# A change to a kernel

A Trainium2 kernel in raw Bass for eight cores. Each change is traced through the code before it is run; then its result is given, and at the end why.

## The inputs

From the reference program:

~~~python
D_MODEL = 1024
BATCH = 1
SEQ = 512
DEPTH = 1
HEAD_DIM = 64
ATTN_SCALE = HEAD_DIM ** -0.5
NSA_HEADS = 8
NSA_KV = 2
NSA_REP = NSA_HEADS // NSA_KV
NSA_WIDTH = NSA_HEADS * HEAD_DIM
CMP_LEN = 32
CMP_STRIDE = 16
CMP_HIDDEN = 256
SEL_LEN = 64
SEL_TOPN = 8
NSA_WINDOW = 512
SWA_HEADS = 8
SWA_KV = 2
SWA_REP = SWA_HEADS // SWA_KV
SWA_WIDTH = SWA_HEADS * HEAD_DIM
SWA_WINDOW = 128
Q_BLOCK = 128
D_FF = 2816
FFN_RES = 0.5
RMS_EPS = 1e-6
NEG_INF = -1e30
SEL_BONUS = 1e4
IN_SIZES = (NSA_WIDTH, 2 * NSA_KV * HEAD_DIM, 2 * NSA_KV * HEAD_DIM, 2 * NSA_KV * HEAD_DIM,
            3 * NSA_HEADS, SWA_WIDTH, 2 * SWA_KV * HEAD_DIM, 2 * D_MODEL)
IN_WIDTH = NSA_WIDTH + 6 * NSA_KV * HEAD_DIM + 3 * NSA_HEADS + SWA_WIDTH + 2 * SWA_KV * HEAD_DIM + 2 * D_MODEL
kernel_name = "hybrid_nsa_swa_sink_macaron_adaln"
_drawn_inputs = setup_inputs
def setup_inputs(seed: int = 0) -> dict:
    key = jax.random.key(seed)
    ks = jax.random.split(key, 25)
    L, D = DEPTH, D_MODEL
    def nrm(k, shape, scale):
        return jax.random.normal(k, shape, jnp.float32) * scale
    return {
        "x": nrm(ks[0], (BATCH, SEQ, D), 1.0),
        "c": nrm(ks[1], (BATCH, D), 1.0),
        "w_ada": nrm(ks[2], (L, D, 9 * D), D ** -0.5),
        "b_ada": nrm(ks[3], (L, 9 * D), 0.01),
        "g_ffn1": 1.0 + nrm(ks[4], (L, D), 0.02),
        "w1_gate": nrm(ks[5], (L, D, D_FF), D ** -0.5),
        "w1_up": nrm(ks[6], (L, D, D_FF), D ** -0.5),
        "w1_down": nrm(ks[7], (L, D_FF, D), D_FF ** -0.5),
        "g_mix": 1.0 + nrm(ks[8], (L, D), 0.02),
        "w_in": nrm(ks[9], (L, D, IN_WIDTH), D ** -0.5),
        "cmp_pos_k": nrm(ks[10], (L, CMP_LEN, HEAD_DIM), 0.1),
        "cmp_w1_k": nrm(ks[11], (L, CMP_LEN, HEAD_DIM, CMP_HIDDEN), (CMP_LEN * HEAD_DIM) ** -0.5),
        "cmp_w2_k": nrm(ks[12], (L, CMP_HIDDEN, HEAD_DIM), CMP_HIDDEN ** -0.5),
        "cmp_pos_v": nrm(ks[13], (L, CMP_LEN, HEAD_DIM), 0.1),
        "cmp_w1_v": nrm(ks[14], (L, CMP_LEN, HEAD_DIM, CMP_HIDDEN), (CMP_LEN * HEAD_DIM) ** -0.5),
        "cmp_w2_v": nrm(ks[15], (L, CMP_HIDDEN, HEAD_DIM), CMP_HIDDEN ** -0.5),
        "sinks": nrm(ks[16], (L, SWA_KV, SWA_REP), 1.0),
        "w_up_a": nrm(ks[17], (L, NSA_WIDTH, D), NSA_WIDTH ** -0.5),
        "w_up_b": nrm(ks[18], (L, SWA_WIDTH, D), SWA_WIDTH ** -0.5),
        "w_out": nrm(ks[19], (L, D, D), D ** -0.5),
        "g_ffn2": 1.0 + nrm(ks[20], (L, D), 0.02),
        "w2_gate": nrm(ks[21], (L, D, D_FF), D ** -0.5),
        "w2_up": nrm(ks[22], (L, D, D_FF), D ** -0.5),
        "w2_down": nrm(ks[23], (L, D_FF, D), D_FF ** -0.5),
        "g_final": 1.0 + nrm(ks[24], (D,), 0.02),
    }
def setup_inputs(seed=0):
    import zlib
    import numpy as np
    out = dict(_drawn_inputs(seed))
    spreads = {}
    factors = {'b_ada': 4.536,
     'g_ffn1': 6.8,
     'g_mix': 7.871,
     'cmp_pos_k': 8.0,
     'cmp_pos_v': 33.032,
     'g_ffn2': 7.691,
     'g_final': 8.091,
     'sinks': 8.0}
    for name, (base, spread) in spreads.items():
        noise = np.random.default_rng([zlib.crc32(name.encode()), seed]).standard_normal(out[name].shape)
        drawn = base * np.exp(spread * noise) if base else spread * noise
        out[name] = __import__('jax').numpy.asarray(drawn.astype(out[name].dtype))
    for name, factor in factors.items():
        out[name] = (out[name] * factor).astype(out[name].dtype)
    return out
~~~

## The kernel

This version passes the check below. Parts that the changes do not touch are left out, as marked.

~~~python
import math
from contextlib import ExitStack
import numpy as np
import concourse.bass as bass
from concourse import mybir
F32 = mybir.dt.float32
F32R = mybir.dt.float32r
I32 = mybir.dt.int32
ALU = mybir.AluOpType
ACT = mybir.ActivationFunctionType
AX = mybir.AxisListType
CORES = 8
P = 128
D = 1024
DT = D // P
T = 512
QT = T // P
# ... lines 18 to 20 left out
FT = FF // P
GROUPS = FT // 2
DH = 64
HEADS = 8
# ... lines 25 to 27 left out
CMP_LEN, CMP_STRIDE = 32, 16
NCB = T // CMP_STRIDE
# ... lines 30 to 36 left out
HALF = D // 2
X_TILES = 2
HT = T // 2
V_G, V_SLOPE, V_SINK, V_FLAG = 72, 104, 108, 112
V_END = 113
B_ALL, B_SWA, B_CMP = 0, T, T + 2 * P
# ... lines 43 to 51 stand in the diff
CHUNKS = -(-FF // CH)
chunk_width = lambda c: min(CH, FF - c * CH)
SLOT = 2048
# ... lines 55 to 64 left out
STREAM = Q + [n for both in zip(CW1["k"], CW1["v"]) for n in both] + GM[0] + GM[1] + UP[0] + UP[1] + OUT + GU[0]
# ... lines 66 to 77 left out
def counter():
    n = [0]
    def step(by=1):
# ... lines 81 to 83 left out
def split_terms(hi_a, lo_a, hi_b, lo_b):
    return ((hi_a, hi_b), (lo_a, hi_b), (hi_a, lo_b))
def allocate(nc, ctx):
# ... lines 87 to 89 left out
    def at(name, shape, dt, kb):
        return nc.alloc_sbuf_tensor_at(name, shape, dt, offset=base + int(kb * 1024))
# ... lines 92 to 96 left out
    k.at, k.sem = at, sem
    k.bank = [ctx.enter_context(nc.psum_tensor(f"bank{i}", [P, 512], F32)) for i in range(8)]
    k.hT = at("hT", [P, DT, T], F32, 0)
    k.uh = at("u_hi", [P, DT, T], F32R, 16)
    k.ul = at("u_lo", [P, DT, T], F32R, 32)
    k.vec = at("vec", [P, V_END], F32, 48)
    k.mod_raw = at("mod_raw", [P, 72], F32, 48.5)
    k.mod = at("mod", [P, 72], F32, 48.875)
    k.gain = at("gain", [P, 3, DT], F32, 49.25)
    k.gate = at("gate", [P, 3, DT], F32, 49.375)
    k.stat = at("stat", [P, 4, QT], F32, 49.5)
    k.rstd = at("rstd", [P, QT], F32, 49.5625)
    k.ones = at("ones", [P, 1], F32, 49.625)
    k.half = at("minus_half_mean", [P, 1], F32, 50.125)
    k.warm = at("table_warmer", [P, 1], F32, 49.6875)
# ... lines 112 to 117 left out
    k.idF = at("identF", [P, P], F32, 50.5)
    k.cw2 = at("cmp_w2", [P, 2, 2, DH], F32, 51)
    k.cpos = at("cmp_pos", [P, 2, CMP_LEN // 2], F32, 52)
    k.wgn = at("w_nsa_gates", [P, DT, 3 * HEADS], F32, 52.25)
    k.tab = at("distance_tables", [P, B_END], F32, 53.25)
    def parts(name, shape, raw_kb, hi_kb):
# ... lines 124 to 131 stand in the diff
    k.sil = at("f1_sil", [P, 2, T], F32, 122)
# ... lines 133 to 139 stand in the diff
    k.vraw = at("v_w_raw", [P, DT, 3 * P], F32, 170)
    k.vlo = at("v_w_lo", [P, DT, 3 * P], F32R, 170)
# ... lines 142 to 148 stand in the diff
            "kb": at("kT_sliding", [P, 2 * P], F32, 4)}
    k.v = at("values", [P, QT, 3, P], F32, 5)
    k.blk = at("cmp_blocks", [P, 2, CMP_LEN // 2, KV, NCB], F32, 142)
# ... lines 152 to 166 left out
    k.sq = at("own_squares", [P, DT, OWN], F32, 16)
    k.xn = at("own_xn", [P, DT, OWN], F32, 18)
# ... lines 169 to 176 left out
def norm_buffers(k, n, sq, total, xn, u32, ss, bc):
    s, at = Record(), k.at
    s.sq = at(f"sq{n}", [P, 4, T], F32, sq)
    s.sum = at(f"sq_sum{n}", [P, T], F32, total)
    s.xn = [at(f"xn{n}_{j}", [P, T], F32, kb) for j, kb in enumerate(xn)]
    s.u32 = [at(f"u32_{n}_{j}", [P, T], F32, kb) for j, kb in enumerate(u32)]
    s.s_sq, s.s_sum, s.s_sqmm, s.s_chain = (k.sem(f"n{n}_{x}") for x in ("sq", "sum", "sqmm", "chain"))
    s.s_rstd, s.s_bc, s.s_xn = (k.sem(f"n{n}_{x}") for x in ("rstd", "bc", "xn"))
    s.s_uh, s.s_u32, s.s_ul = (k.sem(f"n{n}_{x}") for x in ("uh", "u32", "ul"))
    s.ss, s.bc = [k.bank[i] for i in ss], [k.bank[i] for i in bc]
    return s
def tokens_of(half):
    return slice(0, T) if half is None else slice(half * HT, (half + 1) * HT)
def norm_scalar_square(k, s, act, t, half=None):
    if t >= 4:
        act.wait_ge(s.s_sum, (half or 0) * (DT - 2) + max(1, t - 4))
    cols = tokens_of(half)
    k.nc.scalar.activation(s.sq[:, t % 4, cols], k.hT[:, t, cols], ACT.Square).then_inc(s.s_sq, 1)
def norm_sum(k, s, eng, builder, t, half=None):
    eng.wait_ge(s.s_sq, (half or 0) * DT + t + 1)
    if t > 1 or half:
        eng.wait_ge(s.s_sum, (half or 0) * (DT - 2) + t - 1)
    cols = tokens_of(half)
    builder.tensor_tensor(s.sum[:, cols], s.sq[:, 0, cols] if t == 1 else s.sum[:, cols], s.sq[:, t % 4, cols],
                          ALU.add).then_inc(s.s_sum, 1)
def norm_tensor_sums(k, s, pe, half=None):
    cols, h = tokens_of(half), half or 0
    for first, squares in ((True, s.sum[:, cols]), (False, s.sq[:, (DT - 1) % 4, cols])):
# ... lines 205 to 212 left out
def norm_tensor_broadcast(k, s, pe, half=None):
    cols, h = tokens_of(half), half or 0
    pe.wait_ge(s.s_rstd, h + 1)
    for q in range((cols.stop - cols.start) // P):
        rstd = k.rstd[:, cols.start // P + q:cols.start // P + q + 1]
        mm = k.nc.tensor.matmul(s.bc[h][:, q * P:(q + 1) * P], rstd.to_broadcast([P, P]), k.idF[:, :],
                                start=True, stop=True)
    mm.then_inc(s.s_bc, 1)
def vector_rsqrt(k, dve, chain, total, rstd, done, before=0):
    parts, cols = rstd.shape
    v, i, half, y = (k.stat[0:parts, j, 0:cols] for j in range(4))
    V = k.nc.vector
# ... lines 225 to 235 left out
    for step in range(3):
# ... lines 237 to 245 left out
def norm_xn(k, s, eng, builder, rms, t, half=None):
    if t >= 3:
        eng.wait_ge(s.s_u32, (half or 0) * DT + t - 2)
    cols = tokens_of(half)
    builder.tensor_tensor(s.xn[t % 3][:, cols], k.hT[:, t, cols], rms, ALU.mult).then_inc(s.s_xn, 1)
def norm_low(k, s, eng, builder, t, half=None):
    eng.wait_ge(s.s_u32, (half or 0) * DT + t + 1)
    cols = tokens_of(half)
    builder.tensor_tensor(k.ul[:, t, cols], s.u32[t % 3][:, cols], k.uh[:, t, cols].bitcast(F32), ALU.subtract)\
        .then_inc(s.s_ul, 1)
def norm_scalar_modulate(k, s, act, A, B, t, half=None):
    cols, h = tokens_of(half), half or 0
    act.wait_ge(s.s_xn, h * DT + t + 1)
    k.nc.scalar.activation(k.uh[:, t, cols], s.xn[t % 3][:, cols], ACT.Identity, bias=B[:, t:t + 1],
                           scale=A[:, t:t + 1]).then_inc(s.s_uh, 1)
    if t >= 3:
        act.wait_ge(s.s_ul, h * DT + t - 2)
    k.nc.scalar.activation(s.u32[t % 3][:, cols], s.xn[t % 3][:, cols], ACT.Identity, bias=B[:, t:t + 1],
                           scale=A[:, t:t + 1]).then_inc(s.s_u32, 1)
def split_hi(k, act, hi, raw, done):
    k.nc.scalar.activation(hi, raw, ACT.Copy).then_inc(done, 1)
def split_lo(builder, lo, raw, hi, done):
    builder.tensor_tensor(lo, raw, hi.bitcast(F32), ALU.subtract).then_inc(done, 1)
def build(nc, a):
    with ExitStack() as ctx:
# ... lines 271 to 288 stand in the diff
        s_used = S("slot_used")
        s_k, s_k_out, s_v, s_v_out = S("k_projected"), S("k_copied"), S("v_projected"), S("v_copied")
# ... lines 291 to 325 left out
            pe.wait_ge(s_slot[PLACE[i]], 16 * loads)
        GLAST = GROUPS - 1
# ... lines 328 to 348 stand in the diff
                order.append((b, p))
                turned[b, p] = len(order)
# ... lines 351 to 359 left out
        def scores_bank(b, p):
# ... lines 361 to 364 left out
            return bank[g if b == "kb" else 2 + g][:, pr * w:(pr + 1) * w]
        with nc.Block() as block:
# ... lines 367 to 421 stand in the diff
                    if g == 2:
# ... lines 423 to 429 stand in the diff
                    elif g == 4:
# ... lines 431 to 438 stand in the diff
                        sp.wait_ge(s_used, FREED_BY[i])
                    elif j == 0:
                        sp.wait_ge(s_up[1], GROUPS)
                    elif j == 2:
                        sp.wait_ge(s_dn_mm, DT * GLAST)
# ... lines 444 to 452 left out
                    elif j == 12:
                        sp.wait_ge(s_k, KTS)
                        sp.wait_ge(s_v, QT)
                    sp.dma_start(k.slot[j][:, :], a.stream[i]).then_inc(s_slot[j], 16)
                sp.wait_ge(s_h3, 3)
                sp.dma_start(a.out.rearrange("(t p) n -> p t n", p=P), k.out[:, :, :]).then_inc(s_store, 16)
                sp.wait_ge(s_store, 16)
# ... lines 460 to 475 stand in the diff
                    norm_sum(k, n2, pool, G, t, 1)
                pool.wait_ge(s_bank, DT * GROUPS + DT)
                G.tensor_copy(k.ho[:, :, :], k.hT[:, :, OWN0:T]).then_inc(s_ho, 1)
                for t in range(DT):
                    pool.wait_ge(n2.s_u32, DT + t + 1)
                    G.tensor_copy(k.uo[:, t], n2.u32[t % 3][:, OWN0:T]).then_inc(s_uo, 1)
                wide = lambda x: x.unsqueeze(2).to_broadcast([P, DT, OWN])
                pool.wait_ge(s_h2, 2)
                G.tensor_tensor(k.hg[:, :, :], k.ho[:, :, :], wide(k.gain[:, 2]), ALU.mult).then_inc(n3.s_u, 1)
                pool.wait_ge(s_h3, 2)
                G.tensor_tensor(k.hg[:, :, :], k.ho[:, :, :], wide(k.vec[:, V_G + 3 * DT:V_G + 4 * DT]), ALU.mult)\
                    .then_inc(n4.s_u, 1)
            @block.scalar
# ... lines 489 to 510 stand in the diff
                    if g >= 1:
                        act.wait_ge(s_hid[s], g)
                    A.activation(k.sil[:, s], gu_bank(g, s, 0)[:, :], ACT.Silu).then_inc(s_sil[s], 1)
# ... lines 514 to 545 stand in the diff
                act.wait_ge(s_ada_used, len(ADA_ORDER))
                split_hi(k, act, k.vhi[:, :, :], k.vraw[:, :, :], s_v_hi)
                def square2(half, t):
                    act.wait_ge(s_bank, DT * (GLAST + half) + t + 1)
# ... lines 550 to 621 left out
                exps("kb")
# ... lines 623 to 643 left out
                def own_squares(o, h_done):
                    for h in range(2):
                        act.wait_ge(h_done, h + 1)
                        tiles = slice(h * QT, (h + 1) * QT)
# ... lines 648 to 650 left out
                for c in range(CHUNKS):
# ... lines 652 to 658 left out
                    A.activation(k.hidT2[:, c % 2, 0:n].rearrange("p f i -> p (f i)"), bank[4 + c % 2][:, 0:n * OWN],
                                 ACT.Copy).then_inc(s_hT2_out, 1)
                rows_out(STREAM[-1], s_d2_out)
                own_squares(n4, s_h3)
            @block.vector
# ... lines 664 to 689 stand in the diff
                def hidden(g, s):
                    dve.wait_ge(s_sil[s], g + 1)
                    dve.wait_ge(s_up[s], g + 1)
                    V.tensor_tensor(k.hid[:, s], k.sil[:, s], gu_bank(g, s, 1)[:, :], ALU.mult)\
                        .then_inc(s_hid[s], 1)
                def hidden_lo(g, s):
                    dve.wait_ge(s_hid_hi[s], g + 1)
                    x = g % 2 * 2 + s
                    V.tensor_tensor(k.hidl[:, x], k.hid[:, s], k.hidh[:, x].bitcast(F32), ALU.subtract)\
                        .then_inc(s_hid_lo[s], 1)
                def add_down(g, m):
                    dve.wait_ge(s_dn_mm, g * DT + m + 1)
# ... lines 702 to 758 stand in the diff
                            dve.wait_ge(s_k_hi, i + 1)
                            split_lo(V, k.klo[:, i], k.kraw[:, i], k.khi[:, i], s_k_lo)
                        dve.wait_ge(s_ada_used, len(ADA_ORDER))
                        V.tensor_tensor(k.mod[:, 3 * DT:], k.mod_raw[:, 3 * DT:], k.vec[:, 3 * DT:9 * DT], ALU.add)\
                            .then_inc(s_mod, 1)
                        dve.wait_ge(s_mod, 3)
# ... lines 765 to 915 left out
                for h in range(2):
                    tiles = slice(h * QT, (h + 1) * QT)
# ... lines 918 to 933 left out
            def _(pe):
                M = nc.tensor.matmul
                def gate_up(g, s, kts, parts=(0, 1)):
                    _, hi, lo = gu_parts(g, s)
                    for part in parts:
                        out = gu_bank(g, s, part)[:, :]
                        for kt in kts:
                            for j, (w, x) in enumerate(split_terms(hi[:, part, kt], lo[:, part, kt],
                                                                   k.uh[:, kt], k.ul[:, kt])):
                                mm = M(out, w, x, start=(kt == 0 and j == 0), stop=(kt == DT - 1 and j == 2))
# ... lines 944 to 958 stand in the diff
                            for j, (l, r) in enumerate(split_terms(hi[:, s, w], lo[:, s, w], k.hidh[:, x], k.hidl[:, x])):
                                mm = M(bank[4 + m % 4][:, :], l, r, start=(s == 0 and j == 0), stop=(s == 1 and j == 2))
                        mm.then_inc(s_dn_mm, 1)
                def down_last(half, m):
                    _, hi, lo = k.dn_last
# ... lines 964 to 970 left out
                    elif u >= len(LAST_BANKS):
                        pe.wait_ge(s_bank, GLAST * DT + u - len(LAST_BANKS) + 1)
                    for s in range(2):
                        x = GLAST % 2 * 2 + s
                        for j, (l, r) in enumerate(split_terms(hi[:, s, w], lo[:, s, w], k.hidh[:, x, cols],
                                                               k.hidl[:, x, cols])):
# ... lines 977 to 1004 stand in the diff
                for m in range(DT):
                    if m == 2:
# ... lines 1007 to 1043 left out
                def both_halves(out, x, w, n, first, last):
                    for h in range(2):
                        mm = M(out[h * OWN:(h + 1) * OWN, 0:n], x, w[:, h * n:(h + 1) * n], start=first, stop=last,
                               skip_group_check=True)
# ... lines 1048 to 1247 left out
    return np.concatenate([every, slide, cmp_], axis=1).astype(np.float32), (t >= CMP_LEN - 1).astype(np.float32)
def kernel(**inputs):
# ... lines 1250 to 1254 left out
    at = {"qn": 0, "kc": 512, "vc": 640, "ks": 768, "vs": 896, "kw": 1024, "vw": 1152, "gn": 1280, "qs": 1304,
          "kb": 1816, "vb": 1944, "ga": 2072, "gb": 2072 + D}
    tiles = lambda w: w.reshape(-1, P, w.shape[-1])
    part = lambda name, n: w_in[:, at[name]:at[name] + n]
# ... lines 1259 to 1267 left out
    put(Q, tiles(np.concatenate([part("qn", HEADS * DH)[:, head_order], part("qs", HEADS * DH)[:, head_order]],
                                axis=1)))
# ... lines 1270 to 1277 left out
    gate_order = (np.arange(2)[:, None, None] * 3 + np.arange(3)[None, :, None]
                  + np.arange(PAIRS)[None, None, :] * 6).reshape(-1)
    by_output = lambda w: w.reshape(DT, P, FT, P).transpose(2, 1, 0, 3)
# ... lines 1281 to 1287 stand in the diff
        wgn=tiles(part("gn", 3 * HEADS)[:, gate_order]).transpose(1, 0, 2),
        cw2=np.stack([x[n][0].reshape(2, P, DH).transpose(1, 0, 2) for n in ("cmp_w2_k", "cmp_w2_v")], axis=1),
        cpos=np.stack([x[n][0].reshape(CMP_LEN // 2, P).T for n in ("cmp_pos_k", "cmp_pos_v")], axis=1),
        stream=np.stack([blocks[n] for n in STREAM]), ident=np.eye(P, dtype=np.float32))
    shared = {n: np.ascontiguousarray(v) for n, v in shared.items()}
    vec = [cols(x["b_ada"][0])] + [cols(x[n].reshape(D)) for n in ("g_ffn1", "g_mix", "g_ffn2", "g_final")]
    vec += [halves(np.asarray(SLOPES, np.float32)), halves(x["sinks"].reshape(HEADS))]
    cores = []
# ... lines 1296 to 1309 stand in the diff
    r = run(nc, [{f"in_{n}": v for n, v in core.items()} for core in cores], core_ids=list(range(CORES)))
    return np.concatenate([np.ascontiguousarray(r.results[core]["out_T"].T) for core in range(CORES)], axis=0)[None]
~~~

## The check

Each version is built for the chip and then run in the instruction-level simulator with its race detector on. The run must end, and the outputs must be finite and agree with the reference within bounds. A version can fail by a data race, a semaphore race, a deadlock, NaN or inf, wrong values, a read of memory that it has not written, or a refusal by the build. The simulator fills memory that was never written with NaN and refuses most reads of bytes that still belong to an earlier tile.

## Change 1, to the kernel above

~~~diff
--- before.py
+++ after.py
@@ -43,9 +43,14 @@
 B_END = B_CMP + NCB
 ADA_ORDER = [c * DT + t for t in range(DT) for c in (0, 1)] + list(range(2 * DT, 9 * DT))
 ADA_RING = 4
-ADA_FIRST = 16
-ADA_EXTRA = 8
+ADA_EXTRA = 4
+ADA_BUFS = ADA_RING + ADA_EXTRA
+ADA_GATE = 3 * DT
 ADA_PER_GROUP = 6
+FIRST = 4
+FIRST_W = FIRST * 2 * P
+SLICES = 5
+WARM = 12
 K_TILES = ["kc", "vc", "ks", "kw", "kb"]
 KTS = len(K_TILES)
 CH = 512
@@ -124,8 +129,9 @@
         return (at(f"f1_raw_{name}", shape, F32, raw_kb), at(f"f1_hi_{name}", shape, F32R, hi_kb),
                 at(f"f1_lo_{name}", shape, F32R, raw_kb))
     k.gu = parts("gu", [P, 2, 2, DT, P], 58, 74)
-    k.gu_early = [parts(f"gu_early{s}", [P, 2, DT, P], kb, kb + 8) for s, kb in enumerate((150, 182))]
+    k.first = parts("first", [P, SLICES, FIRST, 2, P], 150, 170)
     k.dn = parts("dn", [P, 2, D], 90, 98)
+    k.dn_early = parts("dn_early", [P, 2, D], 150, 158)
     k.dn_last = parts("dn_last", [P, 2, D], 58, 66)
     k.hidh = at("f1_hid_hi", [P, 4, T], F32R, 106)
     k.hidl = at("f1_hid_lo", [P, 4, T], F32R, 114)
@@ -133,7 +139,9 @@
     k.hid = at("f1_hid", [P, 2, T], F32, 126)
     k.ada = at("ada_ring", [P, ADA_RING, D], F32, 130)
     k.cbc = at("c_broadcast", [P, D], F32, 146)
-    k.ada_extra = [at(f"ada_extra{j}", [P, D], F32, kb) for j, kb in enumerate((166, 170, 174, 178, 118, 122, 126, 198))]
+    k.ada_extra = [at(f"ada_extra{j}", [P, D], F32, kb) for j, kb in enumerate((190, 194, 198, 202))]
+    k.c_row = at("c_row", [1, D], F32, 112)
+    k.ones_row = at("ones_row", [1, P], F32, 116)
     k.kraw = at("k_w_raw", [P, KTS, DT, P], F32, 150)
     k.klo = at("k_w_lo", [P, KTS, DT, P], F32R, 150)
     k.khi = at("k_w_hi", [P, KTS, DT, P], F32R, 182)
@@ -142,7 +150,8 @@
     k.vhi = at("v_w_hi", [P, DT, 3 * P], F32R, 130)
     k.uo = at("u_own", [P, DT, OWN], F32, 202)
     k.ho = at("h_own", [P, DT, OWN], F32, 204)
-    k.norm1 = norm_buffers(k, 1, sq=90, total=98, xn=(106, 108, 110), u32=(112, 114, 116), ss=(4,), bc=(5,))
+    k.sq1 = at("sq1", [P, 4, T], F32, 90)
+    k.y1 = [at(f"y1_{j}", [P, T], F32, kb) for j, kb in enumerate((106, 108, 110))]
     k.rms1 = at("rms1_broadcast", [P, T], F32, 100)
     k.norm2 = norm_buffers(k, 2, sq=142, total=122, xn=(124, 126, 128), u32=(110, 112, 118), ss=(2, 6), bc=(3, 7))
     k.kT = {"ks": at("kT_selected", [P, T], F32, 0), "kw": at("kT_window", [P, T], F32, 2),
@@ -271,18 +280,24 @@
         k = allocate(nc, ctx)
         S = k.sem
         bank = k.bank
-        n1, n2 = k.norm1, k.norm2
+        n2 = k.norm2
         s_vec, s_c, s_consts, s_idf, s_ones = S("vec_in"), S("c_in"), S("consts_in"), S("identity_in"), S("ones_set")
         s_x = [S(f"x_in{part}") for part in range(DT // X_TILES)]
         s_csil = S("c_silu")
-        s_ada_raw = [S(f"ada_in{j}") for j in range(ADA_RING + ADA_EXTRA)]
+        s_ada_raw = [S(f"ada_in{j}") for j in range(ADA_BUFS)]
         s_ada_used, s_rms1 = S("ada_used"), S("rms1_copied")
+        s_c_spread = S("c_spread")
+        s_sq1, s_ss1, s_chain1, s_rstd1, s_bc1 = (S(f"n1_{x}") for x in ("sq", "sums", "chain", "rstd", "bc"))
+        s_y1, s_uh1, s_ul1 = (S(f"n1_{x}") for x in ("y", "uh", "ul"))
+        s_slice_in = [S(f"first_in{j}") for j in range(SLICES)]
+        s_slice_hi, s_slice_lo, s_step = S("first_hi"), S("first_lo"), S("first_step")
+        bank_ss1, bank_bc1 = bank[7], bank[6]
         s_mod1, s_mod = S("mod1_ready"), S("mod_ready")
         pair = lambda name: [S(f"f1_{name}{s}") for s in range(2)]
         s_raw_gu, s_gu_hi, s_gu_lo = pair("gu_in"), pair("gu_hi"), pair("gu_lo")
         s_gate, s_up, s_sil = pair("gate"), pair("up"), pair("silu")
         s_hid, s_hid_hi, s_hid_lo = pair("hid"), pair("hid_hi"), pair("hid_lo")
-        s_raw_dn = pair("dn_in")
+        s_raw_dn, s_raw_dn1 = pair("dn_in"), pair("dn_early_in")
         s_dn_hi, s_dn_lo, s_dn_mm, s_bank = S("f1_dn_hi"), S("f1_dn_lo"), S("f1_down"), S("f1_down_bank_free")
         s_kv_in, s_k_hi, s_k_lo, s_v_hi, s_v_lo = S("kv_w_in"), S("k_w_hi"), S("k_w_lo"), S("v_w_hi"), S("v_w_lo")
         s_slot = [S(f"slot_in{j}") for j in range(SLOTS)]
@@ -328,21 +343,19 @@
         row_halves = [slice(h * HALF // 2, (h + 1) * HALF // 2) for h in range(2)]
         LAST_BANKS = (4, 5, 6, 7, 0, 1)
         V_BANK = (2, 3, 7, 5)
-        early = ADA_FIRST + 4
-        ada_of_group = [[early], list(range(early + 1, 3 * DT))]
-        ada_of_group += [list(range(i, i + ADA_PER_GROUP)) for i in range(3 * DT, len(ADA_ORDER), ADA_PER_GROUP)]
+        ada_of_group = [[], [], list(range(ADA_GATE, ADA_GATE + ADA_PER_GROUP))]
+        ada_of_group += [list(range(i, i + ADA_PER_GROUP))
+                         for i in range(ADA_GATE + ADA_PER_GROUP, len(ADA_ORDER), ADA_PER_GROUP)]
         ada_of_group += [[] for _ in range(GROUPS - len(ada_of_group))]
-        def ada_buffer(i):
-            first = ADA_RING + ADA_EXTRA
-            j = i if i < first else (i - first) % ADA_RING
-            return j, 1 + (i - first) // ADA_RING if i >= first else 0
         def ada_weights(i):
-            j, _ = ada_buffer(i)
+            j = i % ADA_BUFS
             return k.ada[:, j] if j < ADA_RING else k.ada_extra[j - ADA_RING][:, :]
         def gu_parts(g, s):
-            return [x[:, :] for x in k.gu_early[s]] if g == 1 else [x[:, s] for x in k.gu]
+            return [x[:, s] for x in k.gu]
+        def dn_parts(g):
+            return k.dn_last if g == GLAST else k.dn_early if g == 1 else k.dn
         def gu_bank(g, s, part):
-            return bank[6 + part if (g, s) == (1, 0) else part * 2 + s]
+            return bank[(4 if g == 1 else 0) + part * 2 + s]
         turned, order = {}, []
         for b in BR:
             for p in range(PAIRS):
@@ -367,55 +380,54 @@
             @block.sync
             def _(sp):
                 def load_ada(i):
-                    j, before = ada_buffer(i)
-                    if before:
-                        last = max(x for x in range(i) if ada_buffer(x)[0] == j)
-                        sp.wait_ge(s_ada_used, last + 1)
-                    sp.dma_start(ada_weights(i), a.w_ada[ADA_ORDER[i]]).then_inc(s_ada_raw[j], 16)
+                    if i >= ADA_BUFS:
+                        sp.wait_ge(s_ada_used, i - ADA_BUFS + 1)
+                    sp.dma_start(ada_weights(i), a.w_ada[ADA_ORDER[i]]).then_inc(s_ada_raw[i % ADA_BUFS], 16)
+                def load_slice(kt):
+                    if kt >= SLICES:
+                        sp.wait_ge(s_step, kt - SLICES + 1)
+                    sp.dma_start(k.first[0][:, kt % SLICES].rearrange("p f c n -> p (f c n)"), a.gu_first[kt])\
+                        .then_inc(s_slice_in[kt % SLICES], 16)
                 def load_gu(g, s):
-                    if g == 1:
-                        sp.wait_ge(s_gu_lo[s], 1)
-                    elif g == 2:
-                        sp.wait_ge(s_up[s], 1)
-                        sp.wait_ge(s_gu_lo[s], 2)
-                    elif g >= 1:
+                    if g >= 3:
                         sp.wait_ge(s_up[s], g)
-                    sp.dma_start(gu_parts(g, s)[0], a.gu1[g * 2 + s]).then_inc(s_raw_gu[s], 16)
+                    sp.dma_start(gu_parts(g, s)[0], a.gu1[g * 2 + s - FIRST]).then_inc(s_raw_gu[s], 16)
                 def load_dn(g):
-                    last = g == GLAST
-                    if last:
+                    if g == GLAST:
                         sp.wait_ge(s_up[0], GROUPS)
                         sp.wait_ge(s_dn_hi, 2 * g)
-                    elif g >= 1:
+                    elif g == 0:
+                        sp.wait_ge(s_ss1, DT)
+                    elif g == 1:
+                        sp.wait_ge(s_up[1], 2)
+                    elif g == 2:
+                        sp.wait_ge(s_dn_mm, DT)
+                    else:
                         sp.wait_ge(s_dn_mm, DT * g)
                     for s in range(2):
-                        sp.dma_start((k.dn_last if last else k.dn)[0][:, s], a.dn1[g * 2 + s])\
-                            .then_inc(s_raw_dn[s], 16)
-                sp.dma_start(k.vec[:, :], a.vec).then_inc(s_vec, 16)
-                xT = a.xT.rearrange("(t p) n -> p t n", p=P)
+                        sp.dma_start(dn_parts(g)[0][:, s], a.dn1[g * 2 + s])\
+                            .then_inc((s_raw_dn1 if g == 1 else s_raw_dn)[s], 16)
+                sp.dma_start(k.c_row[:, :], a.c).then_inc(s_c, 16)
                 for part in range(DT // X_TILES):
                     tiles = slice(part * X_TILES, (part + 1) * X_TILES)
-                    sp.dma_start(k.hT[:, tiles], xT[:, tiles]).then_inc(s_x[part], 16)
-                sp.dma_start(k.cbc[:, :], a.c.to_broadcast([P, D])).then_inc(s_c, 16)
-                load_gu(0, 0)
-                load_ada(0)
-                load_ada(1)
-                load_gu(0, 1)
-                for i in range(2, ADA_FIRST):
-                    if i == 6:
-                        load_gu(1, 0)
+                    sp.dma_start(k.hT[:, tiles], a.xT[:, tiles]).then_inc(s_x[part], 16)
+                sp.dma_start(k.vec[:, :], a.vec).then_inc(s_vec, 16)
+                for kt in range(DT):
+                    load_ada(2 * kt)
+                    load_ada(2 * kt + 1)
+                    load_slice(kt)
+                load_gu(2, 0)
+                load_gu(2, 1)
+                load_dn(0)
+                for i in range(2 * DT, ADA_GATE):
                     load_ada(i)
-                load_gu(1, 1)
-                for i in range(ADA_FIRST, 3 * DT):
-                    if i == ADA_FIRST + 4:
-                        load_dn(0)
-                    load_ada(i)
-                load_gu(2, 0)
-                for g in range(GROUPS):
-                    pieces = [i + ADA_RING for i in ada_of_group[g] if 3 * DT <= i + ADA_RING < len(ADA_ORDER)]
+                load_dn(1)
+                for g in range(2, GROUPS):
+                    first = ADA_GATE if g == 2 else ADA_GATE + ADA_BUFS + (g - 3) * ADA_PER_GROUP
+                    pieces = [i for i in range(first, ADA_GATE + ADA_BUFS + (g - 2) * ADA_PER_GROUP) if i < len(ADA_ORDER)]
                     for i in pieces[:3]:
                         load_ada(i)
-                    if 2 <= g < GLAST:
+                    if g < GLAST:
                         load_gu(g + 1, 0)
                     for i in pieces[3:]:
                         load_ada(i)
@@ -423,7 +435,7 @@
                         for dst, src in ((k.cw2[:, :, :, :], a.cw2), (k.cpos[:, :, :], a.cpos),
                                          (k.wgn[:, :, :], a.wgn), (k.tab[:, :], a.tab)):
                             sp.dma_start(dst, src).then_inc(s_consts, 16)
-                    if 1 <= g < GLAST:
+                    if g < GLAST:
                         load_gu(g + 1, 1)
                     if g == 3:
                         sp.dma_start(k.kraw[:, 0:2], a.wk[:, 0:2]).then_inc(s_kv_in, 16)
@@ -431,8 +443,7 @@
                         sp.dma_start(k.kraw[:, 2:], a.wk[:, 2:]).then_inc(s_kv_in, 16)
                     elif g == 5:
                         sp.dma_start(k.vraw[:, :, :], a.wv).then_inc(s_kv_in, 16)
-                    if g >= 1:
-                        load_dn(g)
+                    load_dn(g)
                 for i, name in enumerate(STREAM):
                     j = PLACE[i]
                     if FREED_BY[i]:
@@ -460,16 +471,8 @@
             @block.gpsimd
             def _(pool):
                 G = nc.gpsimd
+                G.memset(k.ones_row[:, :], 1.0).then_inc(s_ones, 1)
                 G.memset(k.ones[:, :], 1.0).then_inc(s_ones, 1)
-                pool.wait_ge(s_gu_hi[0], 1)
-                raw, hi, lo = gu_parts(0, 0)
-                split_lo(G, lo, raw, hi, s_gu_lo[0])
-                pool.wait_ge(s_rms1, 1)
-                norm_xn(k, n1, pool, G, k.rms1[:, :], 0)
-                for t in range(DT):
-                    if t + 1 < DT:
-                        norm_xn(k, n1, pool, G, k.rms1[:, :], t + 1)
-                    norm_low(k, n1, pool, G, t)
                 pool.wait_ge(s_v_hi, 1)
                 split_lo(G, k.vlo[:, :, :], k.vraw[:, :, :], k.vhi[:, :, :], s_v_lo)
                 for t in range(1, DT - 1):
@@ -489,22 +492,28 @@
             def _(act):
                 A = nc.scalar
                 act.dma_start(k.idF[:, :], a.ident).then_inc(s_idf, 16)
+                for h in range(2):
+                    act.wait_ge(s_c_spread, h + 1)
+                    A.activation(k.cbc[:, h * HALF:(h + 1) * HALF], bank[h][:, :], ACT.Silu).then_inc(s_csil, 1)
                 for t in range(DT):
                     if t % X_TILES == 0:
                         act.wait_ge(s_x[t // X_TILES], 16)
-                    norm_scalar_square(k, n1, act, t)
-                act.wait_ge(s_c, 16)
-                A.activation(k.cbc[:, :], k.cbc[:, :], ACT.Silu).then_inc(s_csil, 1)
+                    if t >= 4:
+                        act.wait_ge(s_ss1, t - 3)
+                    A.activation(k.sq1[:, t % 4], k.hT[:, t], ACT.Square).then_inc(s_sq1, 1)
+                def slice_hi(kt):
+                    act.wait_ge(s_slice_in[kt % SLICES], (kt // SLICES + 1) * 16)
+                    split_hi(k, act, k.first[1][:, kt % SLICES], k.first[0][:, kt % SLICES], s_slice_hi)
                 def gu_hi(g, s):
-                    act.wait_ge(s_raw_gu[s], (g + 1) * 16)
+                    act.wait_ge(s_raw_gu[s], (g - 1) * 16)
                     raw, hi, _ = gu_parts(g, s)
                     split_hi(k, act, hi, raw, s_gu_hi[s])
                 def dn_hi(g):
-                    raw, hi, _ = k.dn_last if g == GLAST else k.dn
+                    raw, hi, _ = dn_parts(g)
                     if g == GLAST:
                         act.wait_ge(s_up[1], GROUPS)
                     for s in range(2):
-                        act.wait_ge(s_raw_dn[s], (g + 1) * 16)
+                        act.wait_ge((s_raw_dn1 if g == 1 else s_raw_dn)[s], max(1, g) * 16)
                         split_hi(k, act, hi[:, s], raw[:, s], s_dn_hi)
                 def silu(g, s):
                     act.wait_ge(s_gate[s], g + 1)
@@ -514,32 +523,46 @@
                 def hid_hi(g, s):
                     act.wait_ge(s_hid[s], g + 1)
                     A.activation(k.hidh[:, g % 2 * 2 + s], k.hid[:, s], ACT.Copy).then_inc(s_hid_hi[s], 1)
-                gu_hi(0, 0)
-                act.wait_ge(n1.s_bc, 1)
-                A.activation(k.rms1[:, :], n1.bc[0][:, :], ACT.Copy).then_inc(s_rms1, 1)
-                gu_hi(0, 1)
+                slice_hi(0)
                 for t in range(DT):
-                    act.wait_ge(s_mod1, 2 * t + 2)
-                    norm_scalar_modulate(k, n1, act, k.gain[:, 0], k.mod[:, 0:DT], t)
-                    if t == 2:
-                        gu_hi(1, 0)
-                gu_hi(1, 1)
-                A.activation(k.warm[:, :], k.ones[:, :], ACT.Silu)
-                for g in range(GROUPS):
+                    act.wait_ge(s_y1, t + 1)
+                    A.activation(k.uh[:, t], k.y1[t % 3][:, :], ACT.Identity, bias=k.mod[:, t:t + 1]).then_inc(s_uh1, 1)
+                    if t == 0:
+                        A.activation(k.rms1[:, :], bank_bc1[:, :], ACT.Copy).then_inc(s_rms1, 1)
+                    if t + 1 < DT:
+                        slice_hi(t + 1)
+                gu_hi(2, 0)
+                silu(0, 0)
+                silu(0, 1)
+                hid_hi(0, 0)
+                silu(1, 0)
+                hid_hi(0, 1)
+                silu(1, 1)
+                hid_hi(1, 0)
+                hid_hi(1, 1)
+                gu_hi(2, 1)
+                dn_hi(0)
+                silu(2, 0)
+                dn_hi(1)
+                gu_hi(3, 0)
+                silu(2, 1)
+                act.wait_ge(s_dn_mm, DT)
+                hid_hi(2, 0)
+                hid_hi(2, 1)
+                gu_hi(3, 1)
+                for g in range(3, GROUPS):
                     silu(g, 0)
-                    if g >= 2:
-                        dn_hi(g - 1)
+                    dn_hi(g - 1)
                     hid_hi(g, 0)
                     silu(g, 1)
-                    if 1 <= g < GLAST:
+                    if g < GLAST:
                         gu_hi(g + 1, 0)
                     hid_hi(g, 1)
-                    if 1 <= g < GLAST:
+                    if g < GLAST:
                         gu_hi(g + 1, 1)
-                    if g == 0:
-                        dn_hi(0)
                     if g == GLAST - 1:
                         act.wait_ge(s_kv_in, 48)
+                        act.wait_ge(s_ada_used, len(ADA_ORDER))
                         for i in range(KTS):
                             split_hi(k, act, k.khi[:, i], k.kraw[:, i], s_k_hi)
                 dn_hi(GLAST)
@@ -664,26 +687,39 @@
             def _(dve):
                 V = nc.vector
                 def ada(i):
-                    (j, before), tile = ada_buffer(i), ADA_ORDER[i]
-                    if i == 0:
-                        dve.wait_ge(s_csil, 1)
-                    dve.wait_ge(s_ada_raw[j], 16 * (before + 1))
+                    tile = ADA_ORDER[i]
+                    dve.wait_ge(s_ada_raw[i % ADA_BUFS], 16 * (i // ADA_BUFS + 1))
                     V.scalar_tensor_tensor(ada_weights(i), ada_weights(i), 1.0, k.cbc[:, :], ALU.mult, ALU.mult,
                                            accum_out=k.mod_raw[:, tile:tile + 1]).then_inc(s_ada_used, 1)
                 def mod1(t):
                     dve.wait_ge(s_ada_used, 2 * t + 2)
-                    both = lambda x: x.rearrange("p (c n) -> p c n", c=2)[:, :, t:t + 1]
-                    V.tensor_tensor(both(k.mod[:, 0:2 * DT]), both(k.mod_raw[:, 0:2 * DT]), both(k.vec[:, 0:2 * DT]),
-                                    ALU.add).then_inc(s_mod1, 1)
-                    dve.wait_ge(s_mod1, 2 * t + 1)
-                    V.scalar_tensor_tensor(k.gain[:, 0, t:t + 1], k.mod[:, DT + t:DT + t + 1], 1.0,
-                                           k.vec[:, V_G + t:V_G + t + 1], ALU.add, ALU.mult).then_inc(s_mod1, 1)
+                    V.tensor_tensor(k.mod[:, t:t + 1], k.mod_raw[:, t:t + 1], k.vec[:, t:t + 1], ALU.add)\
+                        .then_inc(s_mod1, 1)
+                    V.scalar_tensor_tensor(k.gain[:, 0, t:t + 1], k.mod_raw[:, DT + t:DT + t + 1],
+                                           k.vec[:, V_G + t:V_G + t + 1], k.gain[:, 0, t:t + 1], ALU.mult, ALU.add)\
+                        .then_inc(s_mod1, 1)
+                def first_y(t):
+                    dve.wait_ge(s_mod1, 2 * t + 3)
+                    if t == 0:
+                        dve.wait_ge(s_bc1, 1)
+                    elif t == 1:
+                        dve.wait_ge(s_rms1, 1)
+                    V.scalar_tensor_tensor(k.y1[t % 3][:, :], k.hT[:, t], k.gain[:, 0, t:t + 1],
+                                           k.rms1[:, :] if t else bank_bc1[:, :], ALU.mult, ALU.mult).then_inc(s_y1, 1)
+                def first_low(t):
+                    dve.wait_ge(s_uh1, t + 1)
+                    V.scalar_tensor_tensor(k.ul[:, t], k.y1[t % 3][:, :], k.mod[:, t:t + 1], k.uh[:, t].bitcast(F32),
+                                           ALU.add, ALU.subtract).then_inc(s_ul1, 1)
+                def slice_lo(kt):
+                    dve.wait_ge(s_slice_hi, kt + 1)
+                    raw, hi, lo = (x[:, kt % SLICES] for x in k.first)
+                    split_lo(V, lo, raw, hi, s_slice_lo)
                 def gu_lo(g, s):
-                    dve.wait_ge(s_gu_hi[s], g + 1)
+                    dve.wait_ge(s_gu_hi[s], g - 1)
                     raw, hi, lo = gu_parts(g, s)
                     split_lo(V, lo, raw, hi, s_gu_lo[s])
                 def dn_lo(g):
-                    raw, hi, lo = k.dn_last if g == GLAST else k.dn
+                    raw, hi, lo = dn_parts(g)
                     for s in range(2):
                         dve.wait_ge(s_dn_hi, g * 2 + 1 + s)
                         split_lo(V, lo[:, s], raw[:, s], hi[:, s], s_dn_lo)
@@ -702,57 +738,72 @@
                     V.scalar_tensor_tensor(k.hT[:, m], bank[4 + m % 4][:, :], k.gate[:, 0, m:m + 1], k.hT[:, m],
                                            ALU.mult, ALU.add).then_inc(s_bank, 1)
                 dve.wait_ge(s_vec, 16)
-                for t in range(1, DT - 1):
-                    norm_sum(k, n1, dve, V, t)
-                dve.wait_ge(n1.s_sqmm, 1)
-                vector_rsqrt(k, dve, n1.s_chain, n1.ss[0][:, 0:QT], k.rstd[:, :], n1.s_rstd)
+                V.scalar_tensor_tensor(k.gain[:, 0], k.vec[:, DT:2 * DT], 1.0, k.vec[:, V_G:V_G + DT], ALU.add, ALU.mult)\
+                    .then_inc(s_mod1, 1)
+                dve.wait_ge(s_ss1, DT)
+                vector_rsqrt(k, dve, s_chain1, bank_ss1[:, 0:QT], k.rstd[:, :], s_rstd1)
+                dve.wait_ge(s_csil, 2)
+                ada(0)
+                ada(1)
+                dve.wait_ge(s_mod1, 1)
+                mod1(0)
                 for t in range(DT):
-                    ada(2 * t)
-                    ada(2 * t + 1)
-                    mod1(t)
-                    if t == 0:
-                        gu_lo(0, 1)
-                    if t == 3:
-                        gu_lo(1, 0)
-                for i in range(ADA_FIRST, early - 2):
+                    first_y(t)
+                    slice_lo(t)
+                    first_low(t)
+                    if t + 1 < DT:
+                        ada(2 * t + 2)
+                        ada(2 * t + 3)
+                        mod1(t + 1)
+                gu_lo(2, 0)
+                for g in range(2):
+                    for s in range(2):
+                        hidden(g, s)
+                        hidden_lo(g, s)
+                gu_lo(2, 1)
+                dn_lo(0)
+                for i in range(2 * DT, ADA_GATE):
                     ada(i)
-                gu_lo(1, 1)
-                for i in range(early - 2, early):
+                dve.wait_ge(s_ada_used, ADA_GATE)
+                V.tensor_tensor(k.mod[:, 2 * DT:3 * DT], k.mod_raw[:, 2 * DT:3 * DT],
+                                k.vec[:, 2 * DT:3 * DT], ALU.add).then_inc(s_mod, 1)
+                dve.wait_ge(s_mod, 1)
+                V.tensor_scalar(k.gate[:, 0], k.mod[:, 2 * DT:3 * DT], 0.5, None, ALU.mult).then_inc(s_mod, 1)
+                dve.wait_ge(s_mod, 2)
+                pieces = ada_of_group[2]
+                for i in pieces[:3]:
                     ada(i)
-                for g in range(GROUPS):
+                hidden(2, 0)
+                dn_lo(1)
+                for i in pieces[3:]:
+                    ada(i)
+                hidden(2, 1)
+                for m in range(DT):
+                    add_down(0, m)
+                hidden_lo(2, 0)
+                hidden_lo(2, 1)
+                gu_lo(3, 0)
+                for m in range(DT):
+                    add_down(1, m)
+                gu_lo(3, 1)
+                for g in range(3, GROUPS):
                     pieces = ada_of_group[g]
-                    if g >= 2:
-                        for i in pieces[:3]:
-                            ada(i)
+                    for i in pieces[:3]:
+                        ada(i)
                     hidden(g, 0)
                     hidden_lo(g, 0)
-                    if g >= 2:
-                        dn_lo(g - 1)
-                        for i in pieces[3:]:
-                            ada(i)
-                    if g == 1:
-                        for i in pieces:
-                            ada(i)
-                        dve.wait_ge(s_ada_used, 3 * DT)
-                        V.tensor_tensor(k.mod[:, 2 * DT:3 * DT], k.mod_raw[:, 2 * DT:3 * DT],
-                                        k.vec[:, 2 * DT:3 * DT], ALU.add).then_inc(s_mod, 1)
-                        dve.wait_ge(s_mod, 1)
-                        V.tensor_scalar(k.gate[:, 0], k.mod[:, 2 * DT:3 * DT], 0.5, None, ALU.mult).then_inc(s_mod, 1)
-                        dve.wait_ge(s_mod, 2)
-                    if 1 <= g < GLAST:
+                    dn_lo(g - 1)
+                    for i in pieces[3:]:
+                        ada(i)
+                    if g < GLAST:
                         gu_lo(g + 1, 0)
                     hidden(g, 1)
                     hidden_lo(g, 1)
-                    if g == 0:
-                        dn_lo(0)
-                        for i in pieces:
-                            ada(i)
                     if g == GLAST:
                         dn_lo(g)
-                    if g >= 1:
-                        for m in range(DT):
-                            add_down(g - 1, m)
-                    if 1 <= g < GLAST:
+                    for m in range(DT):
+                        add_down(g - 1, m)
+                    if g < GLAST:
                         gu_lo(g + 1, 1)
                     if g == GLAST - 1:
                         for i in range(KTS):
@@ -944,15 +995,16 @@
                         if kts[-1] == DT - 1:
                             mm.then_inc((s_gate, s_up)[part][s], 1)
                 def down(g):
-                    _, hi, lo = k.dn_last if g == GLAST else k.dn
+                    _, hi, lo = dn_parts(g)
                     pe.wait_ge(s_dn_lo, g * 2 + 2)
                     for s in range(2):
                         pe.wait_ge(s_hid_lo[s], g + 1)
                     for m in range(DT):
                         if g or m >= 4:
                             pe.wait_ge(s_bank, g * DT + m - 3)
-                        elif m == 2:
+                        elif m == 0:
                             pe.wait_ge(s_hid[0], 2)
+                            pe.wait_ge(s_hid[1], 2)
                         w = slice(m * P, (m + 1) * P)
                         for s in range(2):
                             x = g % 2 * 2 + s
@@ -977,28 +1029,51 @@
                             mm = M(bank[LAST_BANKS[u % len(LAST_BANKS)]][:, 0:HT], l, r, start=(s == 0 and j == 0),
                                    stop=(s == 1 and j == 2))
                     mm.then_inc(s_dn_mm, 1)
-                pe.wait_ge(s_ones, 1)
+                pe.wait_ge(s_ones, 2)
+                pe.wait_ge(s_c, 16)
+                for h in range(2):
+                    M(bank[h][:, :], k.ones_row[:, :], k.c_row[:, h * HALF:(h + 1) * HALF], start=True, stop=True)\
+                        .then_inc(s_c_spread, 1)
                 pe.wait_ge(s_idf, 16)
-                norm_tensor_sums(k, n1, pe)
-                norm_tensor_broadcast(k, n1, pe)
-                lag = 2
-                for step in range(DT + lag):
-                    if step < DT:
-                        pe.wait_ge(n1.s_ul, step + 1)
-                        for s in range(2):
-                            if step == 0:
-                                pe.wait_ge(s_gu_lo[s], 1)
-                            gate_up(0, s, (step,))
-                    if step >= lag:
-                        pe.wait_ge(s_gu_lo[0], 2)
-                        gate_up(1, 0, (step - lag,))
-                for g in range(1, GROUPS):
-                    for s in range(2) if g > 1 else (1,):
-                        pe.wait_ge(s_gu_lo[s], g + 1)
+                for _ in range(WARM):
+                    M(bank[3][:, 0:P], k.idF[:, :], k.idF[:, :], start=True, stop=True)
+                for t in range(DT):
+                    pe.wait_ge(s_sq1, t + 1)
+                    for q in range(QT):
+                        mm = M(bank_ss1[:, q:q + 1], k.sq1[:, t % 4, q * P:(q + 1) * P], k.ones[:, :],
+                               start=(t == 0 and q == 0), stop=(t == DT - 1), skip_group_check=True)
+                    mm.then_inc(s_ss1, 1)
+                pe.wait_ge(s_rstd1, 1)
+                for q in range(QT):
+                    mm = M(bank_bc1[:, q * P:(q + 1) * P], k.rstd[:, q:q + 1].to_broadcast([P, P]), k.idF[:, :],
+                           start=True, stop=True)
+                mm.then_inc(s_bc1, 1)
+                pe.wait_ge(s_csil, 2)
+                for kt in range(DT):
+                    pe.wait_ge(s_slice_lo, kt + 1)
+                    pe.wait_ge(s_ul1, kt + 1)
+                    if kt == 0:
+                        pe.wait_ge(s_rms1, 1)
+                    _, hi, lo = (x[:, kt % SLICES] for x in k.first)
+                    for f in range(FIRST):
+                        for part in range(2):
+                            out = gu_bank(f // 2, f % 2, part)[:, :]
+                            for j, (w, x) in enumerate(split_terms(hi[:, f, part], lo[:, f, part], k.uh[:, kt],
+                                                                   k.ul[:, kt])):
+                                mm = M(out, w, x, start=(kt == 0 and j == 0), stop=(kt == DT - 1 and j == 2))
+                            if kt == DT - 1:
+                                mm.then_inc((s_gate, s_up)[part][f % 2], 1)
+                    if kt < DT - 1:
+                        mm.then_inc(s_step, 1)
+                for g in range(2, GROUPS):
+                    for s in range(2):
+                        pe.wait_ge(s_gu_lo[s], g - 1)
                         pe.wait_ge(s_sil[s], g)
                         gate_up(g, s, range(DT), (0,))
                         pe.wait_ge(s_hid[s], g)
                         gate_up(g, s, range(DT), (1,))
+                    if g == 2:
+                        down(0)
                     down(g - 1)
                 for m in range(DT):
                     down_last(0, m)
@@ -1281,7 +1356,9 @@
     halves = lambda v: np.repeat(v.reshape(PAIRS, 2).T, OWN, axis=0)
     shared = dict(
         c=x["c"], w_ada=x["w_ada"][0].T.reshape(9 * DT, P, D),
-        gu1=np.stack([by_output(x["w1_gate"][0]), by_output(x["w1_up"][0])], axis=2),
+        gu_first=np.stack([tiles(x[n][0][:, :FIRST * P]).reshape(DT, P, FIRST, P) for n in ("w1_gate", "w1_up")],
+                          axis=3).reshape(DT, P, FIRST_W),
+        gu1=np.stack([by_output(x["w1_gate"][0]), by_output(x["w1_up"][0])], axis=2)[FIRST:],
         dn1=x["w1_down"][0].reshape(FT, P, D),
         wk=np.stack([tiles(part(n, P)).transpose(1, 0, 2) for n in K_TILES], axis=1),
         wv=tiles(np.concatenate([part(n, P) for n in ("vs", "vw", "vb")], axis=1)).transpose(1, 0, 2),
@@ -1296,14 +1373,14 @@
     for core in range(CORES):
         table, flag = _tables(core)
         rolled = np.roll(x["x"][0], -OWN * (core + 1), axis=0)
-        cores.append(dict(shared, xT=np.ascontiguousarray(rolled.T), tab=table,
+        cores.append(dict(shared, xT=np.ascontiguousarray(rolled.T.reshape(DT, P, T).transpose(1, 0, 2)), tab=table,
                           vec=np.ascontiguousarray(np.concatenate(vec + [flag], axis=1))))
     nc = bacc.Bacc("TRN2", target_bir_lowering=False, num_devices=CORES)
     dram = {n: nc.dram_tensor(f"in_{n}", v.shape, mybir.dt.from_np(v.dtype), kind="ExternalInput").ap()
             for n, v in cores[0].items()}
     a = Record()
-    (a.c, a.w_ada, a.gu1, a.dn1, a.wk, a.wv, a.wgn, a.cw2, a.cpos, a.stream, a.ident, a.xT, a.tab,
-     a.vec) = (dram[n] for n in ("c", "w_ada", "gu1", "dn1", "wk", "wv", "wgn", "cw2", "cpos", "stream",
+    (a.c, a.w_ada, a.gu_first, a.gu1, a.dn1, a.wk, a.wv, a.wgn, a.cw2, a.cpos, a.stream, a.ident, a.xT, a.tab,
+     a.vec) = (dram[n] for n in ("c", "w_ada", "gu_first", "gu1", "dn1", "wk", "wv", "wgn", "cw2", "cpos", "stream",
                                  "ident", "xT", "tab", "vec"))
     a.out = nc.dram_tensor("out_T", (D, OWN), F32, kind="ExternalOutput").ap()
     build(nc, a)
~~~

### Trace

1. Hunks in order.
   - Constants: `ADA_BUFS`=8, `ADA_GATE`=24, `FIRST`=4, `SLICES`=5, `WARM`=12.
   - Buffers: `first` raw 150-170 and hi 170-190; `dn_early` 150-158 and 158-166; `ada_extra` 190-206; `c_row` 112-116; `ones_row` at 116; `sq1` 90-98; `y1` 106-112. `norm1` goes.
   - Semaphores: new `s_c_spread`, `n1_*`, `s_slice_*`, `s_step`, `s_raw_dn1`.
   - Helpers: `gu_bank` puts g=1 in banks 4 to 7; `dn_parts` is new; `ada_of_group` is recut.
   - Engines: sync loads reordered; gpsimd loses its `n1` norm work; scalar, vector and tensor starts are rewritten, on scalar and vector with groups 0 to 2 taken out of the main loop; `down` waits at m=0.
   - Host: `gu_first`, `gu1[FIRST:]`, `xT` as [P, DT, T].

2. Host shapes. `tiles(w[:, :512])` is [8,128,512], then [8,128,4,128]; stacked on axis 3 it is [8,128,4,2,128], flattened to 1024 = `FIRST_W`. The destination `"p f c n -> p (f c n)"` matches. `gu1` index `g * 2 + s - FIRST` gives 0 for (2,0) and 17 for (10,1), with 18 blocks left. `xT` transposed to [P,DT,T] matches `a.xT[:, tiles]`.

3. Spread of c. gpsimd writes both memsets, and PE waits `s_ones` 2 and `s_c` 16. K=1 matmuls fill banks 0 and 1 with 512 columns each, exactly one bank. ACT waits `s_c_spread` h+1 and writes the `cbc` halves. DVE waits `s_csil` 2 before `ada(0)`. Banks 0 and 1 are rewritten at kt=0, after PE's `s_csil` 2.

4. Sums in bank 7. Only t=0,q=0 has start. Is column q=1 wrong without start? The Trainium skill (PSUM page) says the first flag clears the whole bank's bits and a later matmul overwrites where the bit is clear. So columns 1 to 3 overwrite at t=0 and add afterwards. `sq1[:, 0]` is rewritten at t=4 after `s_ss1` 1, and at t=7 slot 3 waits 4. `vector_rsqrt` waits 8. Whether the hidden `norm_tensor_sums` used `k.ones` or `k.half` is in left-out lines; nothing printed says the scale changes.

5. Bank 6. PE writes it and DVE `first_y(0)` reads it after `s_bc1`. Could ACT's copy to `rms1` meet that read? ACT first passes `s_y1` 1, the end of the DVE read. PE overwrites bank 6 at kt=0 after `s_rms1` 1; bank 7 is safe after `s_rstd1`. `first_y(1)` waits `s_rms1`. `first_y` takes one PSUM tensor input at most, which is legal.

6. Modulation algebra. `s_mod1` is 1 after the base gain (b+1)*g, then +2 per t. `mod1(t)` adds raw*g, so the total is (raw+b+1)*g as before. `first_y(0)` waits 3, `first_y(7)` waits 17; the total is 17. ACT's bias `mod[:, t]` is complete through `s_y1`. `first_low` forms y+mod minus uh, after `s_uh1` t+1, which also covers its same-engine read of `y1`. `y1[0]` is rewritten at t=3, after `mod1(1)` has waited `s_ada_used` 4, whose last increment comes from `ada(3)`, issued behind `first_low(0)`, and after ACT's read. The unwritten `mod[:, DT:2*DT]` has no printed reader.

7. Slices. Load 5 waits `s_step` 1, load 7 waits 3; PE gives 1 per kt up to 7. `s_slice_in[0]` reads 16 then 32. Circular wait? ACT needs slice 5 at t=4, while PE step 0 needs only `s_csil` 2, `s_slice_lo` 1, `s_ul1` 1 and `s_rms1` 1, all signalled without slice 5. No circle. ACT's `hi` rewrite follows the load, hence `s_step`. At kt=7 each (f,part) increments once: `s_gate[s]` and `s_up[s]` reach 2, f=3 part 1 last.

8. ada ring. Load i waits i-7. Indices 8 to 15 are issued with slices and 16 to 23 need 9 to 16, all met by `ada(0..15)`. At g=2 loads are 24-26, then `load_gu(3,0)` on `s_up[0]` 3, then 27-31, the last waiting 24. DVE consumes 24-26 before `hidden(2,0)` and 27-29 after, so it never needs a load behind a stuck wait. At g=8, loads are 62-67; 67 waits 60, the count after g=7. At g=9, 68-70 then 71, and DVE takes 66-68 before `hidden(9,0)`. `ada_of_group` has 10 lists, the first two empty, plus one more empty; they hold 24 to 71, and with the 24 taken before them that is 72 in all.

9. Transition on ACT and DVE. ACT: silu00, silu01, hid_hi00, silu10, hid_hi01, silu11, hid_hi10, hid_hi11. DVE: hidden and low for (0,0),(0,1),(1,0),(1,1). `silu(1,0)` waits `s_hid[0]` 1, protecting `sil`; `hidden(1,0)` follows `hidden_lo(0,0)`, which waited `s_hid_hi[0]` 1, protecting ACT's read of `hid`. `hid_hi(0,0)` overwrites `y1_0` only after the PE passed `s_ul1` 8.

10. Group 2. PE `gate_up(2,0)` reuses bank 0 after `s_sil[0]` 2 and bank 2 after `s_hid[0]` 2. `down(0)` takes banks 4 to 7 after both `s_hid` 2, covering silu and hidden of g=1. m=4 waits `s_bank` 1; DVE's `add_down(0)` comes after `hidden(2,1)`, whose gates precede `down(0)` on PE. ACT waits `s_dn_mm` 8 before `hid_hi(2,0)` rewrites `hidh[0]`; that needs only add_down(0,0..3), earlier on DVE than `hidden_lo(2,0)`. Does `dn_lo(1)` stall? It needs `dn_hi(1)`, placed before `gu_hi(3,0)`; its load waits `s_up[1]` 2. No cycle.

11. Down weights. `load_dn(0)` waits `s_ss1` 8 over `sq1`. `dn_hi(0)` covers `rms1` at 100-102 after all `first_y`. `dn_early` covers `first` raw after the last slice matmul. `s_raw_dn` counts are 16 for g=0, 32 for g=2, 48 for g=3, and `max(1, g) * 16` agrees. `load_dn(2)` waits 8, `load_dn(3)` 24. `hid_hi(3,0)` rewrites `hidh[2]` after DVE passed `s_dn_mm` 16 in `add_down(1,7)`.

12. Later reuse. `kraw[:, 0:2]` at sync g=3 follows `load_gu(4,1)` on `s_up[1]` 4; the Trainium skill (TensorE page) says matmuls complete in program order, so `down(1)` is finished. `khi` 182-202 crosses `ada_extra` and is guarded by the added `act.wait_ge(s_ada_used, len(ADA_ORDER))`; DVE's ada 66-71 does not depend on it. `uo` and `ho` at 202-206 wait on `s_bank` 96 and later. Slot addresses are left out, but slot loads start after `s_up[1]` 11, past all ada. `gu_hi` and `gu_lo` use g-1: 1 for g=2, 9 for g=10, matching PE.

13. Weighing. No fault was found on the printed lines. The riskiest new access is bank 6, shared by PE, DVE and ACT, closed by `act.wait_ge(s_y1, t + 1)` and PE's `pe.wait_ge(s_rms1, 1)`. Doubt remains over the left-out sum scale and slot positions. The forecast is that this version should pass.

Verdict before the run: it passes the check (chance of passing: 85 in 100).

### Result

The version passed the check. It also gave the right result on a Trainium2 chip.

## Why change 1 passed

A near version failed with a data race:

~~~text
PsumBankConflict: PSUM bank conflict (core 0): DVE READ(bank6) and the earlier Activation READ(bank6) both use PSUM bank 6, partitions 0-31, and nothing orders them: the earlier instruction is Activation instruction #13 and engine DVE is only synchronized with Activation instructions through #11.
Prior Instruction I-581 : ACT Activation wait:S[n1_bc]>=1 out=[dt.float32@rms1_broadcast_112_set:[[512, 128], [1, 512]]] in=[dt.float32@bank6_set:[[512, 128], [1, 512]], 0, 1, 0] func=ActivationFunctionType.Copy  update:S[rms1_copied]++1
[cut]
~~~

From that version to this one:

~~~diff
--- before.py
+++ after.py
@@ -298,5 +298,5 @@
         s_gate, s_up, s_sil = pair("gate"), pair("up"), pair("silu")
         s_hid, s_hid_hi, s_hid_lo = pair("hid"), pair("hid_hi"), pair("hid_lo")
-        s_raw_dn = pair("dn_in")
+        s_raw_dn, s_raw_dn1 = pair("dn_in"), pair("dn_early_in")
         s_dn_hi, s_dn_lo, s_dn_mm, s_bank = S("f1_dn_hi"), S("f1_dn_lo"), S("f1_down"), S("f1_down_bank_free")
         s_kv_in, s_k_hi, s_k_lo, s_v_hi, s_v_lo = S("kv_w_in"), S("k_w_hi"), S("k_w_lo"), S("v_w_hi"), S("v_w_lo")
@@ -406,5 +406,6 @@
                         sp.wait_ge(s_dn_mm, DT * g)
                     for s in range(2):
-                        sp.dma_start(dn_parts(g)[0][:, s], a.dn1[g * 2 + s]).then_inc(s_raw_dn[s], 16)
+                        sp.dma_start(dn_parts(g)[0][:, s], a.dn1[g * 2 + s])\
+                            .then_inc((s_raw_dn1 if g == 1 else s_raw_dn)[s], 16)
                 sp.dma_start(k.c_row[:, :], a.c).then_inc(s_c, 16)
                 for part in range(DT // X_TILES):
@@ -513,5 +514,5 @@
                         act.wait_ge(s_up[1], GROUPS)
                     for s in range(2):
-                        act.wait_ge(s_raw_dn[s], (g + 1) * 16)
+                        act.wait_ge((s_raw_dn1 if g == 1 else s_raw_dn)[s], max(1, g) * 16)
                         split_hi(k, act, hi[:, s], raw[:, s], s_dn_hi)
                 def silu(g, s):
@@ -524,9 +525,9 @@
                     A.activation(k.hidh[:, g % 2 * 2 + s], k.hid[:, s], ACT.Copy).then_inc(s_hid_hi[s], 1)
                 slice_hi(0)
-                act.wait_ge(s_bc1, 1)
-                A.activation(k.rms1[:, :], bank_bc1[:, :], ACT.Copy).then_inc(s_rms1, 1)
                 for t in range(DT):
                     act.wait_ge(s_y1, t + 1)
                     A.activation(k.uh[:, t], k.y1[t % 3][:, :], ACT.Identity, bias=k.mod[:, t:t + 1]).then_inc(s_uh1, 1)
+                    if t == 0:
+                        A.activation(k.rms1[:, :], bank_bc1[:, :], ACT.Copy).then_inc(s_rms1, 1)
                     if t + 1 < DT:
                         slice_hi(t + 1)
~~~

The riskiest place is bank 6, which holds the broadcast rms. DVE reads it in `first_y(0)`, ACT copies it to `rms1`, and PE overwrites it at kt=0 for f=2, part 1.

In the near version ACT's copy waited only on `s_bc1`, the same count that `first_y(0)` waits for. The two reads were then free to overlap. The message shows this: "DVE READ(bank6) and the earlier Activation READ(bank6)", with ACT's I-581 waiting `S[n1_bc]>=1`. The DVE instruction is not named, but it must be `first_y(0)`: it is DVE's only read of bank 6 before `first_y(1)` waits `s_rms1`, and that wait would order DVE after ACT's copy. The diff also gives the g=1 down weights semaphores of their own (`s_raw_dn1`); those lines do not touch bank 6, and the message does not concern them.

In this version the copy stands after `act.wait_ge(s_y1, t + 1)` at t=0, so ACT starts it only once DVE's read has completed. `first_y(1)` waits `s_rms1` and reads SBUF. PE's next write of bank 6 after the broadcast waits `s_rms1` as well, so all three engines are ordered.

The deciding rule comes from the message and from the PSUM skill page: two engines may not use one bank and quadrant at once, two reads included. By that page the near version could also collide on a chip (not run).

The trace in hindsight. The forecast was right. Step 5 decided it: it asked whether ACT's copy could meet DVE's read of bank 6 and closed it with `s_y1` 1. The ring counts (67 waits 60), the slice waits (load 7 waits 3) and the `s_raw_dn` values 16, 32, 48 recount correctly. Step 4 left the scale of the sums open behind left-out lines, and step 12 left slot positions open. The pass settles both as far as the check reaches, and the chip result was right too.

To carry over. When a change makes a second engine read a PSUM bank directly while another engine copies it out, check that one read waits for the other's completion, since a shared wait on the producer leaves the two reads unordered.
